# A change to a kernel

A Trainium2 kernel in raw Bass. Each change is traced through the code before it is run; then its result is given, and at the end why.

## The inputs

From the reference program:

~~~python
D_MODEL = 1024
BATCH = 1
SEQ = 256
DEPTH = 2
HEAD_DIM = 64
BRANCH_DIM = 512
CONV_CH = BRANCH_DIM
CONV_K = 3
ATT_HEADS = BRANCH_DIM // HEAD_DIM
ATT_DIM = ATT_HEADS * HEAD_DIM
RWKV_HEADS = BRANCH_DIM // HEAD_DIM
RWKV_DIM = RWKV_HEADS * HEAD_DIM
DECAY_LORA = 64
AAA_LORA = 64
GATE_LORA = 128
N_BRANCH = 3
MIX_DIM = CONV_CH + ATT_DIM + RWKV_DIM
MOBA_BLOCK = 256
MOBA_TOPK = 3
MOBA_Q_CHUNK = 32
ROPE_THETA = 10000.0
D_FF = 2816
N_EXPERTS = 8
EXPERT_TOPK = 2
MOE_ROWS = 256
LN_EPS = 1e-5
GN_EPS = 64e-5
DN_ALPHA = (2 * DEPTH) ** 0.25
DN_BETA = (8 * DEPTH) ** -0.25
N_DENSE = (DEPTH + 1) // 2
N_MOE = DEPTH // 2
IN_SPLITS = [CONV_CH] * 3 + [ATT_DIM] * 3 + [RWKV_DIM] * 3 + [DECAY_LORA, AAA_LORA, GATE_LORA] + [D_MODEL] * N_BRANCH
P_TOTAL = sum(IN_SPLITS)
SHIFT_DIM = 3 * RWKV_DIM + DECAY_LORA + AAA_LORA + GATE_LORA
kernel_name = "hybrid_conv_moba_rwkv7_deepnorm_moe"
_drawn_inputs = setup_inputs
def setup_inputs(seed: int = 0) -> dict:
    key = jax.random.key(seed)
    ks = jax.random.split(key, 32)
    n = lambda i, shape, s: jax.random.normal(ks[i], shape, jnp.float32) * s
    L = DEPTH
    return {
        "x": n(0, (BATCH, SEQ, D_MODEL), 1.0),
        "w_in": n(1, (L, D_MODEL, P_TOTAL), D_MODEL ** -0.5),
        "conv_w": n(2, (L, CONV_K, CONV_CH), CONV_K ** -0.5),
        "shift_mu": jax.random.uniform(ks[3], (L, SHIFT_DIM), jnp.float32),
        "decay_w0": jax.random.uniform(ks[4], (L, RWKV_DIM), jnp.float32, -4.0, 0.5),
        "decay_w2": n(5, (L, DECAY_LORA, RWKV_DIM), 0.1 * DECAY_LORA ** -0.5),
        "aaa_a0": n(6, (L, RWKV_DIM), 0.1),
        "aaa_w2": n(7, (L, AAA_LORA, RWKV_DIM), AAA_LORA ** -0.5),
        "gate_w2": n(8, (L, GATE_LORA, RWKV_DIM), GATE_LORA ** -0.5),
        "k_k": 1.0 + n(9, (L, RWKV_DIM), 0.1),
        "k_a": 1.0 + n(10, (L, RWKV_DIM), 0.1),
        "r_k": n(11, (L, RWKV_HEADS, HEAD_DIM), 0.1),
        "gn_g": 1.0 + n(12, (L, RWKV_DIM), 0.1),
        "gn_b": n(13, (L, RWKV_DIM), 0.02),
        "w_branch": n(14, (L, MIX_DIM, D_MODEL), BRANCH_DIM ** -0.5),
        "w_out": n(15, (L, D_MODEL, D_MODEL), D_MODEL ** -0.5 * DN_BETA),
        "ln1_g": 1.0 + n(16, (L, D_MODEL), 0.1),
        "ln1_b": n(17, (L, D_MODEL), 0.02),
        "ln2_g": 1.0 + n(18, (L, D_MODEL), 0.1),
        "ln2_b": n(19, (L, D_MODEL), 0.02),
        "ffn_w_gate": n(20, (N_DENSE, D_MODEL, D_FF), D_MODEL ** -0.5),
        "ffn_w_up": n(21, (N_DENSE, D_MODEL, D_FF), D_MODEL ** -0.5),
        "ffn_w_down": n(22, (N_DENSE, D_FF, D_MODEL), D_FF ** -0.5 * DN_BETA),
        "router_w": n(23, (N_MOE, D_MODEL, N_EXPERTS), D_MODEL ** -0.5),
        "moe_w_gate": n(24, (N_MOE, N_EXPERTS, D_MODEL, D_FF), D_MODEL ** -0.5),
        "moe_w_up": n(25, (N_MOE, N_EXPERTS, D_MODEL, D_FF), D_MODEL ** -0.5),
        "moe_w_down": n(26, (N_MOE, N_EXPERTS, D_FF, D_MODEL), D_FF ** -0.5 * DN_BETA),
    }
def setup_inputs(seed=0):
    import zlib
    import numpy as np
    out = dict(_drawn_inputs(seed))
    spreads = {}
    factors = {'decay_w2': 8.0, 'aaa_a0': 5.771, 'k_k': 8.0, 'k_a': 2.775, 'gn_g': 3.312, 'gn_b': 8.0}
    for name, (base, spread) in spreads.items():
        noise = np.random.default_rng([zlib.crc32(name.encode()), seed]).standard_normal(out[name].shape)
        drawn = base * np.exp(spread * noise) if base else spread * noise
        out[name] = __import__('jax').numpy.asarray(drawn.astype(out[name].dtype))
    for name, factor in factors.items():
        out[name] = (out[name] * factor).astype(out[name].dtype)
    return out
~~~

## The kernel

This version passes the check below. Parts that the changes do not touch are left out, as marked.

~~~python
import math
from contextlib import ExitStack
import numpy as np
import concourse.bass as bass
from concourse import mybir
F32 = mybir.dt.float32
F32R = mybir.dt.float32r
I32 = mybir.dt.int32
U32 = mybir.dt.uint32
ALU = mybir.AluOpType
ACT = mybir.ActivationFunctionType
AX = mybir.AxisListType
P = 128
T = 256
D = 1024
KD = D // P
NT = T // P
L = 2
HD = 64
BR = 512
BT = BR // P
DFF = 2816
NPAIR = DFF // (2 * P)
NE = 8
KAPPA = math.exp(-0.5)
ALPHA = (2 * L) ** 0.25
# ... lines 27 to 45 left out
RKV = (0, 2, 4, 1, 3, 5)
UNIT0 = {s[0]: sum(x[2] for x in SEGMENTS[:i]) for i, s in enumerate(SEGMENTS)}
JOB0 = {s[0]: sum(x[3] for x in SEGMENTS[:i]) for i, s in enumerate(SEGMENTS)}
MIX_UNITS = sum(s[2] for s in SEGMENTS)
MIX_JOBS = sum(s[3] for s in SEGMENTS)
FFN_UNITS = 3 * NPAIR
MOE_U0 = 2 * MIX_UNITS + FFN_UNITS
END_U = MOE_U0 + NE * FFN_UNITS
CHUNKS = 6
# ... lines 55 to 57 left out
TAIL = chunk_tile(5)
# ... lines 59 to 111 left out
def trunk(nc, x, x_t, w_in, w_branch, w_out, w2, gate_w2, par, const, const_att, const_moe, ln_gb,
          router, ffn_gate, ffn_up, ffn_down, moe_gate, moe_up, moe_down, out):
    ctx = ExitStack()
    with ctx:
# ... lines 116 to 127 left out
        o_hi = sb("o_hi", [P, BT, T], F32R)
        o_lo = sb("o_lo", [P, BT, T], F32R)
        xtok_at = place["at"]
        merged = sb("merged", [P, KD, T])
        xtok = sb_at("xtok", [P, NT, D], xtok_at)
        cst = sb("cst", [P, C_END])
        prm = sb("prm", [P, L, NPAR])
        small = sb("small", [P, 128])
# ... lines 136 to 162 left out
        xf = sb("xf", [P, KD, T])
        facc = sb("facc", [P, NT, D])
        y_hi = sb("y_hi", [P, D], F32R)
# ... lines 166 to 168 left out
        selt = sb("selt", [P, T], F32R)
# ... lines 170 to 175 left out
        gsel = sb("gsel", [P, NT, NE])
        raw_more = [sb(f"raw_more{i}", [P, UN]) for i in range(2)]
        assert place["at"] <= sc_at
        gb = sb_at("gb", [P, 2, D], sc_at)
        y_lo = sb_at("y_lo", [P, D], sc_at + 4 * 2 * D, F32R)
# ... lines 181 to 184 left out
        W = [nc.alloc_psum_tensor(f"W{i}", [P, 512], F32) for i in range(3)]
        Y = [nc.alloc_psum_tensor(f"Y{i}", [P, 512], F32) for i in range(4)]
        E = nc.alloc_psum_tensor("E", [P, 512], F32)
# ... lines 188 to 203 left out
        S = {}
        def sem(name):
            if name not in S:
                S[name] = ctx.enter_context(nc.semaphore(name))
            return S[name]
# ... lines 209 to 216 left out
        w_used = sem("w_used")
# ... lines 218 to 222 left out
            def link(ins):
                n[0] += 1
                ins.then_inc(s, 1)
                eng.wait_ge(s, n[0])
# ... lines 227 to 229 left out
        def _(sp):
# ... lines 231 to 258 left out
            for k in range(4):
                c = slice(2 * k, 2 * k + 2)
                sp.dma_start(xf[:, c, :], x_t[:, c, :]).then_inc(sem(f"x_full{k}"), 16)
            for l in range(L):
                for kind, where, n, _ in SEGMENTS:
# ... lines 264 to 274 left out
                    else:
                        for q in range(n):
                            load_cols(u + q, 0, w_in[l], where + 256 * (RKV[q] if kind == "rkv" else q))
                            if u + q == 1:
                                sp.dma_start(prm[:], par).then_inc(sem("prm_full"), 16)
                                sp.dma_start(cst[:], const).then_inc(sem("cst_full"), 16)
# ... lines 281 to 285 left out
            def expert_loads(u, cold):
                def load_tile(x, e, c, src, k):
                    pl = place_of(x)
                    back, y = tile_before(x)
                    if isinstance(e, int) and e < back and not cold:
                        if pl[1]:
                            sp.wait_ge(sem("gated"), 8 * L)
                        else:
                            sp.wait_ge(lo_done, u - (u - 1 - pl[0]) % 3)
                    else:
                        done = u + FFN_UNITS * (e - back) + y + 1 + 6 * c
                        sp.wait_ge(lo_done, done if isinstance(done, int) else sp.to_reg(done))
# ... lines 298 to 305 left out
                def head(e):
                    load_in(0, e, moe_gate, 0)
                    load_in(2, e, moe_up, 0)
# ... lines 309 to 312 left out
                def expert(e):
# ... lines 314 to 316 left out
                    for x, w in ((TAIL, moe_gate), (TAIL + 1, moe_up)):
                        load_tile(x, e, 0, w[bass.ds(D * e, D), 2560:DFF], KD)
                    load_out(TAIL + 2, e, 4)
                    load_tile(TAIL + 4, e, 0, moe_down[bass.ds(DFF * e + 2560, 256), :], 2)
                head(0)
                expert(0)
                with sp.Fori(1, NE) as e:
                    head(e)
                    expert(e)
            expert_loads(MOE_U0, False)
# ... lines 327 to 336 stand in the diff
                nc.tensor.matmul(out_ap, lhs[0], rhs[1], start=start, stop=False)
                nc.tensor.matmul(out_ap, lhs[1], rhs[0], start=False, stop=False)
                return nc.tensor.matmul(out_ap, lhs[0], rhs[0], start=False, stop=stop)
            def unit_ready(u, i=0):
                pe.wait_ge(lo_done, u + 1 + 3 * i)
            def job_bank(j, i=0):
                if j >= 3:
                    pe.wait_ge(bank_free[j % 3], j // 3 + i)
                return tiles(W[j % 3][:])
# ... lines 346 to 351 left out
            def proj_unit(u, j, fresh=None, parts=(0, 1)):
# ... lines 353 to 355 left out
                bank = tiles(W[j % 3][:])
                wh, wl = (w[u % 3][:].rearrange("p (k c) -> p k c", k=KD) for w in (w_hi, w_lo))
# ... lines 358 to 364 left out
                if 1 in parts:
                    last.then_inc(w_used, 1)
            def branch_unit(l, b, u, j, parts=(0, 1)):
# ... lines 368 to 371 left out
                wh, wl = (w[u % 3][:].rearrange("p (k c) -> p k c", k=BT) for w in (w_hi, w_lo))
                for h in parts:
                    bank = job_bank(j + h)
# ... lines 375 to 379 left out
                    last.then_inc(w_used if h else sem("half_done"), 1)
# ... lines 381 to 388 left out
            def out_part(l, q, u, t):
                unit_ready(u)
                pe.wait_ge(sem("mlo_ready"), 4 * l + q + 1)
                wh, wl = (w[u % 3][:].rearrange("p (k c) -> p k c", k=2) for w in (w_hi, w_lo))
# ... lines 393 to 400 left out
            def out_units(l, u):
                out_part(l, 0, u, 0)
                out_part(l, 0, u, 1).then_inc(w_used, 1)
# ... lines 404 to 478 left out
            def scores(l, p, c):
# ... lines 480 to 485 left out
                for m in range(2):
# ... lines 487 to 489 left out
                    for part, keys in ((slice(0, 256), t6), (slice(256, 512), t3)):
                        for h in range(2):
                            rows = slice(h * HD, (h + 1) * HD)
# ... lines 493 to 593 left out
            def att_scores(l, part):
                if part == 0:
                    pe.wait_ge(sem("rope_ready"), 4 * l + 4)
                for m in (2 * part, 2 * part + 1):
                    banks = [tiles(Y[(2 + 2 * m + h) % 4][:], 4) for h in range(2)]
# ... lines 599 to 628 left out
                pe.wait_ge(sem("xn_ready"), NT * m + t + 1)
# ... lines 630 to 633 left out
            def gate_up(u, i, f, ts=range(NT), fresh=None):
# ... lines 635 to 638 left out
                bank = tiles(W[odd][:])
                wh, wl = (w[u % 3][:].rearrange("p (k c) -> p k c", k=KD) for w in (w_hi, w_lo))
# ... lines 641 to 655 left out
            def down_part(u, g, t, s, at=0, first=False, final=False):
                wh, wl = (w[u % 3][:].rearrange("p (k c) -> p k c", k=2) for w in (w_hi, w_lo))
# ... lines 658 to 670 left out
            def last_downs(u, g):
# ... lines 672 to 682 left out
                down_part(u, g - 1, 1, 1).then_inc(w_used, 1)
                for s in range(2):
                    last = down_part(u + 1, g, 1, s, 2, final=True)
                last.then_inc(w_used, 1)
# ... lines 687 to 712 left out
            def experts(u, q):
                def tile_ready(x, e, c=0):
                    pe.wait_ge(lo_done, u + FFN_UNITS * e + x + 1 + 6 * c)
                    return w_hi[(u + x) % 3], w_lo[(u + x) % 3]
                def project(bank, x, e, ks, n, mine, c=0):
                    wh, wl = (w[:].rearrange("p (k c) -> p k c", c=n) for w in tile_ready(x, e, c))
# ... lines 719 to 721 left out
                    last.then_inc(w_used, 1)
                def gate(x, e, m, mine, c=0, short=False, rows=None):
# ... lines 724 to 728 left out
                    if rows is not None:
                        pe.wait_ge(sem("rows_ready"), rows + 1)
                    project(W[0], x, e, range(4), 512, mine, c)
                    if rows is not None:
                        pe.wait_ge(sem("rows_ready"), rows + 2)
                    project(W[0], x + 1, e, range(4, KD), 512, mine, c)
                def up(x, e, m, mine, c=0, short=False):
                    if not isinstance(m, int) or m >= 1:
                        pe.wait_ge(sem("hid_made"), m)
                    if short:
                        project(W[1], x, e, range(KD), 256, mine)
                        return
                    project(W[1], x, e, range(4), 512, mine, c)
                    project(W[1], x + 1, e, range(4, KD), 512, mine, c)
                def turn(m, n=4):
                    pe.wait_ge(sem("hid_made"), m + 1)
                    if not isinstance(m, int) or m >= 1:
                        pe.wait_ge(sem("turned_lo"), m)
                    h = hid[:].rearrange("p a t c -> p (a t) c")
# ... lines 748 to 756 stand in the diff
                            cc = slice(h * 512, (h + 1) * 512)
                            last = mm3(Y[h][:], (o_hi[:, i, 0:P], o_lo[:, i, 0:P]), (wh[:, s, cc], wl[:, s, cc]),
                                       first and s == 0, final and s == 1)
                    last.then_inc(w_used, 1)
                def head(e, m, mine, rows=None):
                    gate(0, e, m, mine, rows=rows)
                    up(2, e, m, mine)
                def transpose_sel(n, odd):
                    pe.wait_ge(sem("facc_ready"), n + 1)
                    for t in range(NT):
                        last = transpose(E[:, t * P:(t + 1) * P], sel[:, t, odd, :].bitcast(F32))
# ... lines 768 to 776 left out
                def expert(e, n, odd, follow, rows=None):
# ... lines 778 to 782 left out
                    if rows is not None:
                        pe.wait_ge(sem("sel_ready"), n + 2)
                        select_rows(0, (Y[2], Y[3]))
                    gate(TAIL, e, m + 5, mine, short=True)
                    turn(m + 4)
                    up(TAIL + 1, e, m + 5, mine, short=True)
                    down_half(TAIL + 2, e, m + 4, 0)
                    turn(m + 5, 2)
                    down_half(TAIL + 3, e, m + 4, 1)
# ... lines 792 to 800 stand in the diff
                        pe.wait_ge(sem("rows_ready"), rows + 2)
                    for t, banks in ((0, (Y[2], Y[3])), (1, (E, W[2]))):
                        for h in range(2):
                            to_token, c = selt[:, t * P:(t + 1) * P], slice(h * 512, (h + 1) * 512)
                            nc.tensor.matmul(banks[h][:], to_token, y_lo[:, c], start=True, stop=False)
                            last = nc.tensor.matmul(banks[h][:], to_token, y_hi[:, c], start=False, stop=True)
# ... lines 807 to 812 left out
                head(0, CHUNKS * q, slice(0, P), q)
                with pe.Fori(0, NE // 2 - 1) as i:
                    expert(2 * i, 2 * i + q, 0, True)
# ... lines 816 to 821 stand in the diff
                        "att_scores": att_scores, "probs_t": probs_t, "att_out": att_out}
            for l in range(L):
                for name, *args in TIMELINE:
                    if name in handlers:
                        handlers[name](l, *args)
                if l == 0:
                    first_pair(MIX_UNITS, 0, 0, 1)
                    middle_pairs(MIX_UNITS, 0, 0, NT)
                    last_downs(MIX_UNITS + FFN_UNITS - 2, NPAIR - 1)
# ... lines 831 to 833 left out
            for t in range(NT):
# ... lines 835 to 837 left out
                for k in range(KD):
                    last = nc.tensor.matmul(W[0][:, t * NE:(t + 1) * NE], xf[:, k, t * P:(t + 1) * P], rt_s[:, k, :],
# ... lines 840 to 842 left out
            ones, m0, m1 = cmo[:, E_ONE:E_ONE + P], route[:, 0, R_MASK:R_MASK + NE], route[:, 1, R_MASK:R_MASK + NE]
            nc.tensor.matmul(W[1][:, 32:40], strict, m0, start=True, stop=True)
            nc.tensor.matmul(W[1][:, 40:48], ones, m0, start=True, stop=False)
# ... lines 846 to 854 stand in the diff
            A = nc.scalar.activation
            def split_hi(u, i=0):
                act.wait_ge(raw_full[u % 3], UD * (u // 3 + 1 + i))
                if u >= 3:
                    act.wait_ge(w_used, u - 2 + 3 * i)
                A(w_hi[u % 3][:], raw[u % 3][:], ACT.Copy).then_inc(hi_done, 1)
            def split_expert(u, x, e, n, c=0):
                act.wait_ge(landed[place_of(x)], full_at(x, n) + 16 * c)
                act.wait_ge(w_used, u + FFN_UNITS * e + x - 2 + 6 * c)
                A(w_hi[(u + x) % 3][:], landing(place_of(x))[:], ACT.Copy).then_inc(hi_done, 1)
            def out_of_bank(kind, q, u, j):
                act.wait_ge(w_used, u + 1)
                dst = {"lora": rkvl[:, 12:14, :], "rkv": rkvl[:, 2 * RKV[q % 6]:2 * RKV[q % 6] + 2, :], "conv": share[:, 2 * q:2 * q + 2, :],
# ... lines 868 to 890 left out
            def spill_stream(l):
                if l:
                    act.wait_ge(sem("xn_ready"), 4)
                    act.dma_start(spill.rearrange("(n p) d -> p n d", p=P), xtok[:]).then_inc(sem("spilled"), 16)
# ... lines 895 to 913 left out
            def exps(l, p):
# ... lines 915 to 917 left out
                A(t3[:], t2[:], ACT.Exp, scale=KAPPA).then_inc(sem("act_t3"), 1)
                act.wait_ge(sem("act_t3"), n + 1)
                A(t2[:], t2[:], ACT.Exp, scale=-KAPPA)
                A(state_decay[p], state_decay[p], ACT.Exp, scale=-KAPPA).then_inc(sem("exp_ready"), 1)
# ... lines 922 to 957 left out
                act.wait_ge(sem("centred"), n + 1)
# ... lines 959 to 975 left out
            def copy_x(n, v):
                at = 2 * (LEVELS - 1) * n + 2 * v
                for c in range(NT):
                    act.wait_ge(sem("x_done"), at + c + 1)
                    A(xm[:, 4 * c:4 * c + 4, :], tiles(Y[c][:], 4), ACT.Copy).then_inc(sem("x_ready"), 1)
            def invert(l, p):
                copy_x(2 * l + p, 0)
            def level(l, p, v):
                n = 2 * l + p
                at = 2 * (LEVELS - 1) * n + 2 * (v - 1)
                for c in range(NT):
                    act.wait_ge(sem("mx_done"), at + c + 1)
                    A(mt[:, 4 * c:4 * c + 4, :], tiles(Y[c][:], 4), ACT.Copy).then_inc(sem("mx_ready"), 1)
# ... lines 989 to 996 left out
            def softmax(l, half):
                act.wait_ge(sem("max_ready"), 2 * l + half + 1)
                for h in range(4 * half, 4 * half + 4):
                    A(pr[:, h, 0, :], pr[:, h, 0, :], ACT.Exp, bias=small[:, 16 + 2 * h:17 + 2 * h],
                      accum_out=small[:, 32 + 2 * h:33 + 2 * h])
                    last = A(pr[:, h, 1:3, :], pr[:, h, 1:3, :], ACT.Exp, bias=small[:, 17 + 2 * h:18 + 2 * h],
                             accum_out=small[:, 33 + 2 * h:34 + 2 * h])
                last.then_inc(sem("e_ready"), 1)
            def probs_t(l, part):
                for h in range(4 * part, 4 * part + 4):
                    act.wait_ge(sem("pt_done"), 8 * l + h + 1)
                    A(pr[:, h, :, :].rearrange("p s q -> p (s q)"), Y[h % 3][:, 0:3 * P], ACT.Copy).then_inc(sem("pt_ready"), 1)
            def att_out(l, part):
                if part == 0:
                    act.wait_ge(w_used, layer_unit(l) + UNIT0["branch0"] + 2)
                act.wait_ge(sem("att_done"), 2 * l + part + 1)
                src, name = ((E, "o_half_ready"), (Y[3], "o_hi_ready"))[part]
                A(o_hi[:, 2 * part:2 * part + 2, :], tiles(src[:]), ACT.Copy).then_inc(sem(name), 1)
            def osplit(l, b):
                src = rkvl if b else share
                if b == 0:
                    act.wait_ge(sem("conv_ready"), 2 * l + 2)
                    act.wait_ge(w_used, layer_unit(l))
                else:
                    act.wait_ge(sem("pass_done"), 2 * l + 2)
                    act.wait_ge(w_used, layer_unit(l) + UNIT0["branch1"] + 2)
                A(o_hi[:], src[:, 0:BT, :], ACT.Copy).then_inc(sem("o_hi_ready"), 1)
                if b == 0:
                    return
                act.dma_start(gb[:], ln_gb[2 * l]).then_inc(sem("gb_full"), 16)
# ... lines 1027 to 1029 left out
            def msplit(l, half):
                for q in (2 * half, 2 * half + 1):
                    act.wait_ge(sem("gated"), 8 * l + 4 + q + 1)
                    c = slice(2 * q, 2 * q + 2)
                    A(x_hi[:, c, :], merged[:, c, :], ACT.Copy).then_inc(sem("mhi_ready"), 1)
# ... lines 1035 to 1041 left out
                    act.wait_ge(sem("spilled"), 16)
                act.dma_start(xtok[:], (spill if l else x).rearrange("(n p) d -> p n d", p=P)).then_inc(sem("xres_full"), 16)
                if l:
# ... lines 1045 to 1052 stand in the diff
                for h in range(2):
                    act.wait_ge(sem("xnt_done"), 4 * m + 2 * t + h + 1)
                    A(dst[:, 4 * h:4 * h + 4, t * P:(t + 1) * P], tiles(Y[2 * t + h][:], 4), ACT.Copy).then_inc(sem(name), 1)
            def silu(f, nt, used):
                odd, f = f
                act.wait_ge(w_used, used)
                if not isinstance(f, int) or f >= 2:
                    act.wait_ge(sem("hid_ready"), f - 1)
                A(sil[:, odd, 0:nt, :], tiles(W[odd][:])[:, 0:nt, 0:P], ACT.Silu).then_inc(sem("silu_ready"), 1)
            def hid_hi(g, nt, used, at=0):
                act.wait_ge(sem("ht_done"), g + 1)
                act.wait_ge(w_used, used)
                A(o_hi[:, at:at + 2, 0:nt * P], tiles(W[2][:])[:, :, 0:nt * P], ACT.Copy).then_inc(sem("hhi_ready"), 1)
# ... lines 1066 to 1088 left out
            def experts(u, q, cold):
                def used(x, e, c=0):
                    return u + FFN_UNITS * e + x + 1 + 6 * c
                def sil_of(x, e, m, c=0, n=512):
                    act.wait_ge(w_used, used(x, e, c))
                    if not isinstance(m, int) or m >= 1:
                        act.wait_ge(sem("hid_made"), m)
                    A(sil[:].rearrange("p a t c -> p (a t c)")[:, 0:n], W[0][:, 0:n], ACT.Silu).then_inc(sem("sil_made"), 1)
                def turned_hi(m, n=4, free=None):
                    act.wait_ge(sem("turned"), m + 1)
                    if free is not None:
                        act.wait_ge(w_used, free)
                    A(o_hi[:, 0:n, 0:P], tiles(W[2][:], 4)[:, 0:n, :], ACT.Copy).then_inc(sem("turned_hi"), 1)
                def chunk(e, n, m, x, c=0, first=False):
                    split_expert(u, x + 2, e, n, c)
                    split_expert(u, x + 3, e, n, c)
                    if first:
                        act.wait_ge(sem("selt_done"), n + 1)
                        A(selt[:], E[:, 0:T], ACT.Copy).then_inc(sem("selt_ready"), 1)
# ... lines 1108 to 1112 left out
                def expert(e, n, follow, rows=None):
# ... lines 1114 to 1120 left out
                    sil_of(TAIL, e, m + 5, 0, 256)
                    split_expert(u, TAIL + 3, e, n)
                    if rows is not None:
                        act.wait_ge(w_used, used(TAIL + 1, e))
                        rows_hi(rows, 0, (Y[2], Y[3]))
                    split_expert(u, TAIL + 4, e, n)
                    turned_hi(m + 5, 2, used(TAIL + 2, e))
                    if follow:
                        split_expert(u, 0, e + 1, n + 1)
                        split_expert(u, 1, e + 1, n + 1)
# ... lines 1131 to 1142 stand in the diff
                    split_expert(u, 4, e, n)
                    split_expert(u, 5, e, n)
                if cold:
# ... lines 1146 to 1150 left out
                head(0, q, CHUNKS * q)
                with act.Fori(0, NE // 2 - 1) as i:
                    expert(2 * i, 2 * i + q, True)
# ... lines 1154 to 1159 stand in the diff
                act.wait_ge(sem(f"x_full{k}"), 16)
                A(x_hi[:, c, :], xf[:, c, :], ACT.Copy).then_inc(sem("x_hi_ready"), 1)
            act.dma_start(w2_s[:], w2[0]).then_inc(sem("w2_full"), 16)
# ... lines 1163 to 1171 left out
            for l in range(L):
# ... lines 1173 to 1176 left out
                if l:
                    ln_turned(2, 0)
                    split_expert(MOE_U0, 0, 0, 0)
                    A(xs_hi[:, 0, :], xtok[:, 0, :], ACT.Copy).then_inc(sem("xs_hi_ready"), 1)
                    ln_scale(2, 1)
                    split_expert(MOE_U0, 1, 0, 0)
                    act.wait_ge(sem("xn_ready"), 6)
                    A(xs_hi[:, 1, :], xtok[:, 1, :], ACT.Copy).then_inc(sem("xs_hi_ready"), 1)
# ... lines 1185 to 1194 left out
                act.wait_ge(sem("xn_ready"), 2)
                act.dma_start(gb[:], ln_gb[1]).then_inc(sem("gb_full"), 16)
# ... lines 1197 to 1200 left out
                ln_scale(1, 1)
                ln_turned(1, 1)
            act.wait_ge(sem("top_ready"), 1)
# ... lines 1204 to 1213 stand in the diff
        def _(pool):
            link = chained(pool, "pool_chain")
            nc.gpsimd.memset(small[:], 0.0).then_inc(sem("pool_zero"), 1)
            pool.wait_ge(sem("pool_zero"), 1)
            link(nc.gpsimd.memset(small[:, 8:9], GN_EPS))
            nc.gpsimd.memset(small[:, 9:10], LN_EPS).then_inc(sem("eps_ready"), 1)
            nc.gpsimd.memset(s_s[:], 0.0).then_inc(sem("state_zero"), 1)
        @block.vector
        def _(dve):
            link = chained(dve, "dve_chain")
            V = nc.vector
            def mark(ins, name, value):
                ins.then_inc(sem(name), 1)
                dve.wait_ge(sem(name), value)
# ... lines 1228 to 1231 left out
            def split_expert(u, x, e, c=0):
                dve.wait_ge(hi_done, u + FFN_UNITS * e + x + 1 + 6 * c)
                r = (u + x) % 3
                V.tensor_tensor(w_lo[r][:], landing(place_of(x))[:], w_hi[r][:].bitcast(F32), ALU.subtract).then_inc(lo_done, 1)
# ... lines 1236 to 1250 left out
            def gate_half(l, b, q, h, u, j):
# ... lines 1252 to 1257 left out
                else:
                    dve.wait_ge(w_used, u + 1)
                ft = slice(4 * q + 2 * h, 4 * q + 2 * h + 2)
                free, value = bank_free[(j + h) % 3], (j + h) // 3 + 1
                dst = td[:] if b else merged[:, ft, :]
                V.tensor_tensor(dst, tiles(W[(j + h) % 3][:]), sgate[:, ft, :], ALU.mult).then_inc(free, 1)
                if b:
                    dve.wait_ge(free, value)
# ... lines 1266 to 1278 left out
            def conv(l, half):
# ... lines 1280 to 1282 left out
                ch, cb, cc = (share[:, 4 * s + 2 * half:4 * s + 2 * half + 2, :] for s in range(3))
# ... lines 1284 to 1381 left out
                mark(V.scalar_tensor_tensor(fin1, tiles(Y[0][:]), -1.0 / HD, fin1, ALU.mult, ALU.add), "centred", n + 1)
# ... lines 1383 to 1398 left out
            def rope(l, s):
                src = share[:, 2 * s:2 * s + 2, :]
# ... lines 1401 to 1424 left out
            def att_out(l, part):
                src, name, value = ((E, "o_half_ready", l + 1), (Y[3], "o_hi_ready", 3 * l + 2))[part]
                c = slice(2 * part, 2 * part + 2)
                dve.wait_ge(sem(name), value)
# ... lines 1429 to 1431 left out
            def osplit(l, b):
                dve.wait_ge(sem("o_hi_ready"), 3 * l + b + 1)
                V.tensor_tensor(o_lo[:], (rkvl if b else share)[:, 0:BT, :], o_hi[:].bitcast(F32), ALU.subtract)\
                    .then_inc(sem("o_lo_ready"), 1)
            def msplit(l, half):
                for q in (2 * half, 2 * half + 1):
                    dve.wait_ge(sem("mhi_ready"), 4 * l + q + 1)
                    c = slice(2 * q, 2 * q + 2)
                    V.tensor_tensor(x_lo[:, c, :], merged[:, c, :], x_hi[:, c, :].bitcast(F32), ALU.subtract)\
# ... lines 1441 to 1469 stand in the diff
                    part = slice(4 * h, 4 * h + 4), slice(t * P, (t + 1) * P)
                    V.tensor_tensor(x_lo[:, part[0], part[1]], tiles(Y[2 * t + h][:], 4),
                                    x_hi[:, part[0], part[1]].bitcast(F32), ALU.subtract).then_inc(sem("x_lo_ready"), 1)
            def hidden(f, nt, transposed):
# ... lines 1474 to 1477 left out
                V.tensor_tensor(hid[:, odd, 0:nt, :], sil[:, odd, 0:nt, :], tiles(W[odd][:])[:, 0:nt, P:2 * P],
                                ALU.mult).then_inc(sem("hid_ready"), 1)
            def hid_lo(g, nt, at=0):
                dve.wait_ge(sem("hhi_ready"), g + 1)
                V.tensor_tensor(o_lo[:, at:at + 2, 0:nt * P], tiles(W[2][:])[:, :, 0:nt * P],
                                o_hi[:, at:at + 2, 0:nt * P].bitcast(F32), ALU.subtract).then_inc(sem("hlo_ready"), 1)
# ... lines 1484 to 1507 left out
            def routing():
# ... lines 1509 to 1519 left out
                V.tensor_tensor(cols(R_EXP, 1), cols(R_TOP + 1, 1), cols(R_TOP, 1), ALU.subtract).then_inc(sem("top_ready"), 1)
# ... lines 1521 to 1538 left out
            def experts(u, q, part, cold):
# ... lines 1540 to 1547 left out
                def hid_of(x, e, m, c=0, n=512):
                    dve.wait_ge(sem("sil_made"), m + 1)
                    dve.wait_ge(w_used, used(x, e, c))
# ... lines 1551 to 1553 left out
                    V.tensor_tensor(h, s, W[1][:, 0:n], ALU.mult).then_inc(sem("hid_made"), 1)
                def turned_lo(m, n=4):
                    dve.wait_ge(sem("turned_hi"), m + 1)
                    V.tensor_tensor(o_lo[:, 0:n, 0:P], tiles(W[2][:], 4)[:, 0:n, :], o_hi[:, 0:n, 0:P].bitcast(F32),
                                    ALU.subtract).then_inc(sem("turned_lo"), 1)
# ... lines 1559 to 1567 left out
                def accumulate(e, n):
                    for t, banks in ((0, (Y[2], Y[3])), (1, (E, W[2]))):
                        dve.wait_ge(sem("comb_done"), 2 * n + t + 1)
                        for h in range(2):
                            part = facc[:, t, h * 512:(h + 1) * 512]
                            last = V.scalar_tensor_tensor(part, banks[h][:], gsel[:, t, bass.ds(e, 1)], part, ALU.mult, ALU.add)
                    last.then_inc(sem("facc_ready"), 1)
                def head(e, m):
                    for x in (3, 4, 5):
                        split_expert(u, x, e)
                    hid_of(3, e, m)
                def expert(e, n, follow, rows=None):
# ... lines 1580 to 1589 left out
                    split_expert(u, TAIL + 3, e)
                    hid_of(TAIL + 1, e, m + 5, 0, 256)
                    if rows is not None:
                        rows_lo(rows, 0, (Y[2], Y[3]))
                    split_expert(u, TAIL + 4, e)
                    turned_lo(m + 5, 2)
                    if follow:
                        split_expert(u, 0, e + 1)
                        split_expert(u, 1, e + 1)
# ... lines 1599 to 1612 stand in the diff
                select(0)
                if not cold:
                    split_expert(u, 1, 0)
# ... lines 1616 to 1618 left out
                head(0, CHUNKS * q)
                with dve.Fori(0, NE // 2 - 1) as i:
                    expert(2 * i, 2 * i + q, True)
# ... lines 1622 to 1627 stand in the diff
                V.tensor_tensor(x_lo[:, c, :], xf[:, c, :], x_hi[:, c, :].bitcast(F32), ALU.subtract)\
                    .then_inc(sem("x_lo_ready"), 1)
            split_lo(0)
# ... lines 1631 to 1636 left out
            for l in range(L):
# ... lines 1638 to 1659 left out
                last_down(MIX_UNITS, 0, 0, NT)
                layer_norm(1, 0, 0)
                layer_norm(1, 1, layer_unit(1))
# ... lines 1663 to 1675 stand in the diff
    levels = [((i >> v) % 2 == 0) & ((j >> v) == (i >> v) + 1) for v in range(LEVELS)]
    general = np.concatenate([i == j, (i // HD) == (j // HD), rot, i < j, i <= j] + levels, 1)
    half = HD // 2
# ... lines 1679 to 1684 left out
    moe = np.concatenate([np.ones((P, P)), row, row[:, :NE]], 1)
# ... lines 1686 to 1717 left out
~~~

## The check

Each version is built for the chip and then run in the instruction-level simulator with its race detector on. The run must end, and the outputs must be finite and agree with the reference within bounds. A version can fail by a data race, a semaphore race, a deadlock, NaN or inf, wrong values, a read of memory that it has not written, or a refusal by the build. The simulator fills memory that was never written with NaN and refuses most reads of bytes that still belong to an earlier tile. The race detector takes semaphore waits and drains, with what follows from them, as order. Queue order serves between TensorE's matmuls and transposes, except in the row-tile case below; on another engine it does not order a compute instruction's write after an earlier compute instruction's read, whatever the distance. It also counts as data races, when nothing orders them, two engines on one PSUM bank and 32-partition quadrant, reads included; two matmuls from different row tiles of one tiling mode into one bank and quadrant; and two Pool instructions in which different Q7 cores both read or both write the same 16 partitions, the cores being counted from each operand's start partition. A wait on an engine's compute instruction covers its earlier compute instructions. Most reads of SBUF or PSUM bytes last written under another tensor's name are refused, padding included.

## Change 1, to the kernel above

~~~diff
--- before.py
+++ after.py
@@ -327,10 +327,13 @@
             sp.wait_ge(sem("flag_ready"), 1)
             with sp.If(sp.value_load(flag[0:1, 0:1], min_val=0, max_val=1)):
                 expert_loads(END_U, True)
-            for t in range(NT):
-                sp.wait_ge(sem("out_ready"), t + 1)
-                sp.dma_start(out[t * P:(t + 1) * P, :], xtok[:, t, :]).then_inc(sem("out_stored"), 16)
-            sp.wait_ge(sem("out_stored"), 16 * NT)
+            sp.wait_ge(sem("out_ready"), 1)
+            sp.dma_start(out[0:P, :], xtok[:, 0, :]).then_inc(sem("out_stored"), 16)
+            for h in range(2):
+                c = slice(h * 512, (h + 1) * 512)
+                sp.wait_ge(sem("out_ready"), h + 2)
+                sp.dma_start(out[P:2 * P, c], xtok[:, 1, c]).then_inc(sem("out_stored"), 16)
+            sp.wait_ge(sem("out_stored"), 16 * 3)
         @block.tensor
         def _(pe):
             def mm3(out_ap, lhs, rhs, start, stop):
@@ -748,9 +751,17 @@
                     for i in range(n):
                         last = transpose(tiles(W[2][:], 4)[:, i, :], h[:, i, :])
                     last.then_inc(sem("turned"), 1)
-                def down_half(x, e, m, half, first=False, final=False, c=0):
+                def down_half(x, e, m, half, first=False, final=False, c=0, by_column=False):
                     wh, wl = (w[:].rearrange("p (k c) -> p k c", k=2) for w in tile_ready(x, e, c))
                     pe.wait_ge(sem("turned_lo"), m + 1)
+                    if by_column:
+                        for h in range(2):
+                            cc = slice(h * 512, (h + 1) * 512)
+                            for s in range(2):
+                                last = mm3(Y[h][:], (o_hi[:, 2 * half + s, 0:P], o_lo[:, 2 * half + s, 0:P]),
+                                           (wh[:, s, cc], wl[:, s, cc]), False, s == 1)
+                            last.then_inc(w_used if h else sem("left_done"), 1)
+                        return
                     for s in range(2):
                         i = 2 * half + s
                         for h in range(2):
@@ -792,9 +803,11 @@
                     if rows is not None:
                         pe.wait_ge(sem("rows_ready"), rows + 1)
                         select_rows(1, (Y[2], Y[3]))
-                    down_half(TAIL + 4, e, m + 5, 0, final=True)
+                    down_half(TAIL + 4, e, m + 5, 0, final=True, by_column=not follow)
                     if follow:
                         head(e + 1, m + CHUNKS, slice(P, 2 * P) if not odd else slice(0, P), rows)
+                        combine(n, rows)
+                def combine(n, rows=None):
                     pe.wait_ge(sem("selt_ready"), n + 1)
                     pe.wait_ge(sem("yrows_ready"), n + 1)
                     if rows is not None:
@@ -816,6 +829,16 @@
                     expert(2 * i + 1, 2 * i + q + 1, 1, True, 2 * i + q + 2)
                 expert(NE - 2, q + NE - 2, 0, True)
                 expert(NE - 1, q + NE - 1, 1, False)
+                return combine
+            def last_combine():
+                pe.wait_ge(sem("selt_ready"), NE)
+                for t, banks in ((0, (Y[2], Y[3])), (1, (E, W[2]))):
+                    for h in range(2):
+                        to_token, c = selt[:, t * P:(t + 1) * P], slice(h * 512, (h + 1) * 512)
+                        pe.wait_ge(sem("last_rows_lo"), h + 1)
+                        nc.tensor.matmul(banks[h][:], to_token, y_lo[:, c], start=True, stop=False)
+                        nc.tensor.matmul(banks[h][:], to_token, y_hi[:, c], start=False, stop=True)\
+                            .then_inc(sem("last_comb_done"), 1)
             handlers = {"units": units, "front": front, "back": back, "lora_w": lora_w, "lora_a": lora_a, "ss": ss,
                         "spread": spread, "tok": tok, "scores": scores, "invert": invert, "level": level, "cg": cg, "cu": cu,
                         "cy": cy, "mean": mean, "var": var, "scaled": scaled, "rope": rope, "heads": heads,
@@ -846,9 +869,12 @@
             nc.tensor.matmul(W[1][:, 40:48], strict, m1, start=False, stop=True)
             nc.tensor.matmul(W[1][:, 48:56], ones, m0, start=True, stop=False)
             nc.tensor.matmul(W[1][:, 48:56], ones, m1, start=False, stop=True).then_inc(sem("place_done"), 1)
-            experts(MOE_U0, 0)
+            combine = experts(MOE_U0, 0)
             with pe.If(pe.value_load(flag[0:1, 0:1], min_val=0, max_val=1)):
+                combine(NE - 1)
                 experts(END_U, NE)
+                pe.wait_ge(sem("selt_ready"), 2 * NE)
+            last_combine()
         @block.scalar
         def _(act):
             link = chained(act, "act_chain")
@@ -1045,8 +1071,13 @@
                     act.dma_start(cmo[:], const_moe).then_inc(sem("cmo_full"), 16)
                     act.dma_start(rt_s[:], router).then_inc(sem("cmo_full"), 16)
             def ln_scale(m, t):
-                act.wait_ge(sem("ln_var_ready"), NT * m + t + 1)
-                A(small[:, 50 + t:51 + t], small[:, 81 + 2 * t:82 + 2 * t], ACT.Sqrt, bias=small[:, 9:10])\
+                if t == 0:
+                    A(small[:, 52:53], small[:, 9:10], ACT.Sqrt)
+                act.wait_ge(sem("ln_mean_ready"), NT * m + t + 1)
+                rows, squares = (facc, xf[:, 0:4, :].rearrange("p k t -> p (k t)")) if m == 3 else (xtok, y_lo[:])
+                link(A(squares, rows[:, t, :], ACT.Square, bias=small[:, 80 + 2 * t:81 + 2 * t],
+                       accum_out=small[:, 81 + 2 * t:82 + 2 * t]))
+                A(small[:, 50 + t:51 + t], small[:, 81 + 2 * t:82 + 2 * t], ACT.Sqrt, bias=small[:, 9:10], scale=1.0 / D)\
                     .then_inc(sem("ln_sd_ready"), 1)
             def ln_turned(m, t):
                 dst, name = (xf, "xf_ready") if m == 2 else (x_hi, "x_hi_ready")
@@ -1131,12 +1162,14 @@
                         if rows is not None:
                             rows_hi(rows, 1, (Y[2], Y[3]))
                         split_expert(u, 2, e + 1, n + 1)
+                    if follow:
+                        rows_out(e)
+                        head(e + 1, n + 1, m + CHUNKS)
+                def rows_out(e):
                     act.wait_ge(w_used, used(TAIL + 4, e))
                     for h in range(2):
                         last = A(y_hi[:, h * 512:(h + 1) * 512], Y[h][:], ACT.Copy)
                     last.then_inc(sem("yrows_hi"), 1)
-                    if follow:
-                        head(e + 1, n + 1, m + CHUNKS)
                 def head(e, n, m):
                     split_expert(u, 3, e, n)
                     sil_of(1, e, m)
@@ -1154,6 +1187,11 @@
                     expert(2 * i + 1, 2 * i + q + 1, True, 2 * i + q + 2)
                 expert(NE - 2, q + NE - 2, True)
                 expert(NE - 1, q + NE - 1, False)
+                return rows_out
+            def last_rows_hi():
+                for h, done, value in ((0, sem("left_done"), 1), (1, w_used, END_U)):
+                    act.wait_ge(done, value)
+                    A(y_hi[:, h * 512:(h + 1) * 512], Y[h][:], ACT.Copy).then_inc(sem("last_rows_hi"), 1)
             act.wait_ge(sem("eps_ready"), 1)
             for k in range(4):
                 c = slice(2 * k, 2 * k + 2)
@@ -1204,10 +1242,13 @@
             A(route[:, :, R_EXP:R_EXP + 1], route[:, :, R_EXP:R_EXP + 1], ACT.Exp).then_inc(sem("gexp_ready"), 1)
             act.wait_ge(sem("xn_ready"), 6)
             act.dma_start(gb[:], ln_gb[3]).then_inc(sem("gb_full"), 16)
-            experts(MOE_U0, 0, False)
+            rows_out = experts(MOE_U0, 0, False)
             act.wait_ge(sem("flag_ready"), 1)
             with act.If(act.value_load(flag[0:1, 0:1], min_val=0, max_val=1)):
+                rows_out(NE - 1)
                 experts(END_U, NE, True)
+                act.wait_ge(w_used, END_U + NE * FFN_UNITS)
+            last_rows_hi()
             for t in range(NT):
                 ln_scale(3, t)
         @block.gpsimd
@@ -1441,29 +1482,31 @@
                         .then_inc(sem("mlo_ready"), 1)
                     if half:
                         split_lo(layer_unit(l) + UNIT0["out"] + q)
-            def moments(m, t, src, sums=None):
-                for h in range(2):
-                    part = src[:, t, h * 512:(h + 1) * 512]
-                    if sums:
-                        link(V.scalar_tensor_tensor(part, part, ALPHA, sums[h], ALU.mult, ALU.add))
-                    link(V.bn_stats(small[:, 56 + 12 * t + 6 * h:62 + 12 * t + 6 * h], part))
-                mark(V.bn_aggr(small[:, 80 + 2 * t:82 + 2 * t], small[:, 56 + 12 * t:68 + 12 * t]),
-                     "ln_var_ready", NT * m + t + 1)
-            def normalise(m, t, src):
-                x_t = xtok[:, t, :]
+            def negative_mean(m, t):
+                a = 56 + 2 * t
+                mark(V.tensor_scalar(small[:, 80 + 2 * t:81 + 2 * t], small[:, a:a + 1], small[:, a + 1:a + 2], -1.0 / D,
+                                     ALU.add, ALU.mult), "ln_mean_ready", NT * m + t + 1)
+            def centred(m, t, src):
                 dve.wait_ge(sem("gb_full"), 16 * (m + 1))
-                link(V.scalar_tensor_tensor(x_t, src[:, t, :], small[:, 80 + 2 * t:81 + 2 * t], gb[:, 0, :],
-                                            ALU.subtract, ALU.mult))
+                return V.scalar_tensor_tensor(xtok[:, t, :], src[:, t, :], small[:, 80 + 2 * t:81 + 2 * t], gb[:, 0, :],
+                                              ALU.add, ALU.mult)
+            def normalised(m, t, parts=(slice(0, D),)):
                 dve.wait_ge(sem("ln_sd_ready"), NT * m + t + 1)
                 link(V.reciprocal(small[:, 54 + t:55 + t], small[:, 50 + t:51 + t]))
-                return V.scalar_tensor_tensor(x_t, x_t, small[:, 54 + t:55 + t], gb[:, 1, :], ALU.mult, ALU.add)
+                return [V.scalar_tensor_tensor(xtok[:, t, c], xtok[:, t, c], small[:, 54 + t:55 + t], gb[:, 1, c],
+                                               ALU.mult, ALU.add) for c in parts]
             def layer_norm(m, t, used):
                 if t == 0:
                     dve.wait_ge(sem("sum_done"), m + 1)
                 else:
                     dve.wait_ge(w_used, used)
-                moments(m, t, xtok, (Y[2 * t][:], Y[2 * t + 1][:]))
-                mark(normalise(m, t, xtok), "xn_ready", NT * m + t + 1)
+                for h in range(2):
+                    part = xtok[:, t, h * 512:(h + 1) * 512]
+                    link(V.scalar_tensor_tensor(part, part, ALPHA, Y[2 * t + h][:], ALU.mult, ALU.add,
+                                                accum_out=small[:, 56 + 2 * t + h:57 + 2 * t + h]))
+                negative_mean(m, t)
+                link(centred(m, t, xtok))
+                mark(normalised(m, t)[0], "xn_ready", NT * m + t + 1)
             def turned_lo(m, t):
                 for h in range(2):
                     dve.wait_ge(sem("x_hi_ready"), 4 * (m + 1) + 2 * t + h + 1)
@@ -1599,14 +1642,16 @@
                         if rows is not None:
                             rows_lo(rows, 1, (Y[2], Y[3]))
                         split_expert(u, 2, e + 1)
+                    if follow:
+                        rows_out(n)
+                        head(e + 1, m + CHUNKS)
+                        accumulate(e, n)
+                def rows_out(n):
                     dve.wait_ge(sem("yrows_hi"), n + 1)
                     for h in range(2):
                         c = slice(h * 512, (h + 1) * 512)
                         last = V.tensor_tensor(y_lo[:, c], Y[h][:], y_hi[:, c].bitcast(F32), ALU.subtract)
                     last.then_inc(sem("yrows_ready"), 1)
-                    if follow:
-                        head(e + 1, m + CHUNKS)
-                    accumulate(e, n)
                 if cold:
                     split_expert(u, 0, 0)
                     split_expert(u, 1, 0)
@@ -1622,6 +1667,19 @@
                     expert(2 * i + 1, 2 * i + q + 1, True, 2 * i + q + 2)
                 expert(NE - 2, q + NE - 2, True)
                 expert(NE - 1, q + NE - 1, False)
+                return rows_out, accumulate
+            def last_rows_lo():
+                for h in range(2):
+                    c = slice(h * 512, (h + 1) * 512)
+                    dve.wait_ge(sem("last_rows_hi"), h + 1)
+                    V.tensor_tensor(y_lo[:, c], Y[h][:], y_hi[:, c].bitcast(F32), ALU.subtract).then_inc(sem("last_rows_lo"), 1)
+            def last_accumulate(t):
+                for h, bank in enumerate(((Y[2], Y[3]), (E, W[2]))[t]):
+                    part = facc[:, t, h * 512:(h + 1) * 512]
+                    dve.wait_ge(sem("last_comb_done"), 2 * t + h + 1)
+                    link(V.scalar_tensor_tensor(part, bank[:], gsel[:, t, NE - 1:NE], part, ALU.mult, ALU.add,
+                                                accum_out=small[:, 56 + 2 * t + h:57 + 2 * t + h]))
+                negative_mean(3, t)
             for k in range(4):
                 dve.wait_ge(sem("x_hi_ready"), k + 1)
                 c = slice(2 * k, 2 * k + 2)
@@ -1663,13 +1721,19 @@
                 turned_lo(1, 0)
                 turned_lo(1, 1)
             routing()
-            experts(MOE_U0, 0, 0, False)
+            rows_out, accumulate = experts(MOE_U0, 0, 0, False)
             with dve.If(dve.value_load(flag[0:1, 0:1], min_val=0, max_val=1)):
+                rows_out(NE - 1)
+                accumulate(NE - 1, NE - 1)
                 experts(END_U, NE, 1, True)
-            link(V.engine_nop())
-            for t in range(NT):
-                moments(3, t, facc)
-                normalise(3, t, facc).then_inc(sem("out_ready"), 1)
+            last_rows_lo()
+            last_accumulate(0)
+            last_accumulate(1)
+            link(centred(3, 0, facc))
+            normalised(3, 0)[0].then_inc(sem("out_ready"), 1)
+            link(centred(3, 1, facc))
+            for part in normalised(3, 1, (slice(0, 512), slice(512, D))):
+                part.then_inc(sem("out_ready"), 1)
 def constants():
     i, j = np.arange(P)[:, None], np.arange(P)[None, :]
     rot = np.where((j % HD < HD // 2) & (i == j + HD // 2), -1.0, 0.0) + np.where((j % HD >= HD // 2) & (i == j - HD // 2), 1.0, 0.0)
~~~

### Trace

Step 1. Hunks in order.
- Sync engine tail: three output stores instead of two, on `out_ready` 1, 2, 3; `out_stored` reaches 48.
- PE `down_half`: new `by_column`, banks Y[0] and Y[1], semaphores `left_done` and `w_used`.
- PE `expert`: `by_column=not follow`; `combine` becomes a function, skipped for the last expert.
- PE `experts` returns it; new `last_combine` with Y[2], Y[3], E, W[2], `last_rows_lo`, `last_comb_done`.
- PE tail: `combine(NE - 1)` only under the flag, then `last_combine()`.
- ACT `ln_scale`: dummy Sqrt into small column 52, wait on `ln_mean_ready`, Square over xtok or facc with scratch y_lo or xf, then Sqrt.
- ACT `rows_out` split off; new `last_rows_hi`; tail changed.
- DVE: `moments` and `normalise` become `negative_mean`, `centred`, `normalised`; `layer_norm` rewritten.
- DVE `rows_out`, `last_rows_lo`, `last_accumulate`; tail changed.

Step 2. Stores. DVE emits `normalised(3, 0)` (out_ready 1), then two halves (2 and 3). Store 0 waits 1; the halves wait 2 and 3 and read columns 0:512 and 512:1024 of xtok row tile 1. The final wait is 16*3 = 48 for three DMAs of 16. Producer and consumer slices agree.

Step 3. `by_column`. For h=0: s=0 then s=1, each a three-matmul group, `start=False`, stop at s=1; then `left_done` rises. For h=1 the last matmul increments `w_used`. The old order issued the same twelve matmuls with `final and s == 1` as stop. `half` is 0, so rows i are 0 and 1, as before. One `w_used` increment per tile remains, so that count is unchanged.

Step 4. Last rows on ACT. `last_rows_hi` waits `left_done` ≥ 1, reads Y[0], then waits `w_used` ≥ END_U, reads Y[1]. Without the flag, PE has moved to W[1] columns or `last_combine`, which touches Y[2], Y[3], E, W[2]. Y[0] and Y[1] are different banks, so reading Y[0] while PE fills Y[1] is no collision. y_hi is overwritten there: its PE readers are matmuls of the previous combine, issued before the awaited matmul, and a wait on that matmul covers them.

Step 5. Last rows on DVE and combine. `last_rows_lo` h waits `last_rows_hi` h+1, reads Y[h] after ACT has finished with that bank, and writes y_lo. PE waits `last_rows_lo` 1 for h=0 and 2 for h=1, before reading y_lo and y_hi. ACT reads Y[1] while DVE reads Y[0]: separate banks. `last_comb_done` goes 1, 2, 3, 4 for (t,h) = (0,0), (0,1), (1,0), (1,1); DVE waits 2t+h+1, the same sequence. W[2] was last read by `turned_lo`, earlier on DVE than `last_rows_lo`, so PE's write to it follows through that wait. E was last read by ACT into selt, covered by `selt_ready` ≥ NE, or 2*NE under the flag. Y[2] and Y[3] are read earlier on DVE. No fault in this chain.

Step 6. Flag branch. ACT `rows_out(7)`, DVE `rows_out(7)` and `accumulate(7, 7)`, PE `combine(7)` pair on `yrows_hi` 8, `yrows_ready` 8 and `comb_done` 15 and 16, all stated before the second pass. The counts continue at n = 8. Sync's cold loads wait only on their usual semaphores.

Step 7. New sums. `accum_out` writes small columns 56+2t+h: 56, 57 for t=0, 58, 59 for t=1. `negative_mean` reads a and a+1, computes (s0 + s1) * (-1/D), and writes column 80+2t. `mark` increments `ln_mean_ready` to NT*m+t+1: for m=0 that is 1, 2; for m=3, 7, 8. The sums are linked before being read. Square takes (x - mean)^2 with the column as bias, sums into 81+2t, and Sqrt gives sqrt(sum/D + eps). The arithmetic is right, and `centred` now adds the negative mean. Column 52 takes the dummy result; its other users, apart from GpSimd's memset of all of `small`, if any, lie in omitted lines.

Step 8. Who else touches the row tile that Square reads? Take m=0, t=0. ACT: `rows` is xtok, so after `ln_mean_ready` ≥ 1 it issues a Square reading `xtok[:, 0, :]`, all 1024 columns, and signals `ln_sd_ready` only after the Sqrt. DVE, in the same call: `negative_mean(m, t)`, then `link(centred(m, t, xtok))`. `centred` waits for `gb_full` ≥ 16, then writes `xtok[:, t, :]` in place from `src[:, t, :]`, the same tensor. The DVE wait on `ln_sd_ready` sits in `normalised`, after this write. Could `gb_full` give the order? Its DMA for m=0 is issued in ACT's `osplit` for branch 2, before the output projection, so it says nothing about the Square. The link semaphore is DVE's own.

Step 9. Followed on: both instructions become ready at the same event, the `ln_mean_ready` increment. ACT reads xtok row tile 0 while DVE overwrites it, with no wait from one to the other. The old code did not have this, since ACT's `ln_scale` read only small columns. The pair recurs for t=1 and for m=1 and 2. Some elements may also be squared after centring and scaling by gb, which would spoil the variance, but the unordered access comes first.

Step 10. The m=3 case. Square reads facc, `centred` reads facc and writes xtok: two reads of facc, no conflict. The scratch there is `xf[:, 0:4, :]`, 4*256 = 1024 columns, last read by the router matmuls long before. For t=0 and t=1 the two Square writes are parted by `link`. y_lo as scratch for m < 3 takes 1024 columns and is only written; who last used those overlaid bytes stands in omitted lines, though later DVE writes follow `ln_sd_ready`.

Step 11. Operand legality. The fused DVE add takes one PSUM input, Y or W[2] or E, and one SBUF input, starting at partition 0. The ACT bias and accumulator are [P, 1] fp32. Nothing printed suggests a refusal.

Step 12. Weighing. The tail restructuring holds together on its counts. The in-place `centred` against ACT's Square on xtok is unordered in every run, first met in layer 0's first norm, and no other candidate precedes it. The forecast is a data race on xtok between the Scalar read and the Vector write.

Verdict before the run: it fails with a data race (chance of passing: 3 in 100).

### Result

The version failed with a data race.

~~~text
RaceCondition: Single-core race (core 0)
WRITE(xtok_63) without proper synchronization with prior op READ(xtok_63) which is Activation instruction #219, but this WRITE is only synchronized with Activation instructions through #216.
Prior Instruction I-11169 : ACT Activation wait:S[ln_mean_ready]>=1 out=[dt.float32r@y_lo_108_set:[[1024, 128], [1, 1024]], dt.float32@small_66_set+81:[[128, 128], [1, 1]]] in=[dt.float32@xtok_63_set:[[2048, 128], [1, 1024]], dt.float32@small_66_set+80:[[128, 128], [1, 1]], 1, 0] func=ActivationFunctionType.Square  update:S[act_chain]++1
Current Instruction I-14164 : DVE TensorScalarPtr wait:S[gb_full]>=16 out=[dt.float32@xtok_63_set:[[2048, 128], [1, 1024]]] in=[dt.float32@xtok_63_set:[[2048, 128], [1, 1024]], dt.float32@small_66_set+80:[[128, 128], [1, 1]], dt.float32@gb_107_set:[[2048, 128], [1, 1024]]] op0=AluOpType.add reverse0=False op1=AluOpType.mult reverse1=False apply_transpose=False is_tensor_scalar_addr=False is_scalar_tensor_tensor=True is_tensor_tensor_scan=False negate_second_output=False  update:S[dve_chain]++1
~~~

## Trying a fix

Steps 8 and 9 found this fault. Activation #219 is their Square, I-11169, reading `xtok_63` after `ln_mean_ready` ≥ 1; I-14164 is `centred`, which waits for `gb_full` ≥ 16 and is synchronized with Activation only through #216. The in-place caller, `layer_norm`, needs the missing wait for every m and t.

~~~diff
--- before.py
+++ after.py
@@ -1506,4 +1506,5 @@
                                                 accum_out=small[:, 56 + 2 * t + h:57 + 2 * t + h]))
                 negative_mean(m, t)
+                dve.wait_ge(sem("ln_sd_ready"), NT * m + t + 1)
                 link(centred(m, t, xtok))
                 mark(normalised(m, t)[0], "xn_ready", NT * m + t + 1)
~~~

`ln_sd_ready` rises on the Sqrt that follows the linked Square, so reaching NT * m + t + 1 proves that the row tile has been read. `ln_scale` needs only `ln_mean_ready`, already given, so the wait adds no cycle and no count changes. The final norm still centres beside Square, since it writes a different tensor. The remaining risk is a hidden fault: the overlaid `y_lo` scratch, column 52, or the rewritten tail. Chance of passing: 76 in 100.

The patched version passed the check.

The pass confirms that the added wait closes the reported race and that no fault it hid shows in this check; the patched version was not run on a chip. The patch cures the fault. For m = 0 to 2 it gives up centring beside Square, and it also waits for the small Sqrt. The message says "only synchronized with Activation instructions through #216" and names no wait as its source.

## Why change 1 failed

The rule is that a write by one engine, in place or not, must be ordered after every other engine's read of the old bytes; a wait on a later instruction of the writer does not cover it. In the old kernel ACT's `ln_scale` read only `small`, so the in-place write had no ACT reader beside it.

The engines run in parallel with only semaphores between them, and the Trainium skill's big-picture page calls unsynced access to the same memory a real hazard. A chip could therefore square rows already centred and scaled and get a wrong variance (not run).

The trace in hindsight. The trace's forecast was right. Steps 8 and 9 decided it, and the message names exactly their pair. Step 8's placing of the `gb_full` DMA in `osplit` for branch 2 fits the printed code. One detail in step 4 is false: after `left_done`, the printed PE code without the flag goes on to Y[1] and then to `last_combine`, not to "W[1] columns". The step's own next sentence has PE filling Y[1], so its conclusion about the banks stands. Step 7 left column 52 to omitted lines, and step 10 left the earlier users of y_lo's bytes there. The patched version keeps both lines, so those doubts are settled for the simulator only. The same pass supports the tail chain of steps 4 to 6 as far as the run took it; whether the flag branch was taken is not printed.

To carry over. When a change gives another engine a new read of a tensor that its owner writes again, find the owner's next write to those bytes and check that a wait at or before that write orders it after the read; a wait on a later instruction is too late.
